# A change to a kernel

A Trainium2 kernel in raw Bass. Each change is traced through the code before it is run; then its result is given, and at the end why.

## The inputs

From the reference program:

~~~python
D_MODEL = 1024
BATCH = 1
SEQ = 512
DEPTH = 2
DEC_BATCH = 8
DEC_SEQ = 16
PAST_LEN = 256
CHUNK = 64
WINDOW = 128
WINDOW_CHUNKS = WINDOW // CHUNK
H_A = 8
KV_A = 2
G_A = H_A // KV_A
HD_A = 64
H_B = 8
Q_LORA = 384
KV_LORA = 256
NOPE_B = 64
ROPE_B = 32
HALF_B = ROPE_B // 2
V_B = 64
ROPE_THETA = 10000.0
N_BUCKETS = 32
MAX_DISTANCE = 128
D_FF = int(math.ceil(8 * D_MODEL / 3 / 256)) * 256
EPS = 1e-6
QBLOCK = 128
NEG = -1e30
SPLITS = [H_A * HD_A, KV_A * HD_A, KV_A * HD_A, Q_LORA, KV_LORA, ROPE_B, D_MODEL, D_MODEL]
D_IN = sum(SPLITS)
SPLIT_IDX = [int(i) for i in np.cumsum(SPLITS)[:-1]]
kernel_name = 'hybrid_swa_sink_mla_streaming_step'
_drawn_inputs = setup_inputs
def setup_inputs(seed: int = 0) -> dict:
    key = jax.random.key(seed)
    ks = jax.random.split(key, 24)
    def nrm(i, shape, scale):
        return jax.random.normal(ks[i], shape, jnp.float32) * scale
    wrows = min(WINDOW, PAST_LEN)
    return {
        'x_prompt': nrm(0, (BATCH, SEQ, D_MODEL), 1.0),
        'x_sample': nrm(1, (DEC_BATCH, DEC_SEQ, D_MODEL), 1.0),
        'cache_a_k': nrm(2, (DEPTH, DEC_BATCH, wrows, KV_A, HD_A), 1.0),
        'cache_a_v': nrm(3, (DEPTH, DEC_BATCH, wrows, KV_A, HD_A), 1.0),
        'cache_b_ckv': nrm(4, (DEPTH, DEC_BATCH, PAST_LEN, KV_LORA), 1.0),
        'cache_b_kpe': nrm(5, (DEPTH, DEC_BATCH, PAST_LEN, ROPE_B), 1.0),
        'rel_table': nrm(6, (N_BUCKETS, H_A), 0.5),
        'g_mix': 1.0 + nrm(7, (DEPTH, D_MODEL), 0.01),
        'w_in': nrm(8, (DEPTH, D_MODEL, D_IN), D_MODEL ** -0.5),
        'sink_a': nrm(9, (DEPTH, H_A), 0.5),
        'g_cq': 1.0 + nrm(10, (DEPTH, Q_LORA), 0.01),
        'w_uq': nrm(11, (DEPTH, Q_LORA, H_B * (NOPE_B + ROPE_B)), Q_LORA ** -0.5),
        'g_ckv': 1.0 + nrm(12, (DEPTH, KV_LORA), 0.01),
        'w_ukv': nrm(13, (DEPTH, KV_LORA, H_B * (NOPE_B + V_B)), KV_LORA ** -0.5),
        'w_oa': nrm(14, (DEPTH, H_A * HD_A, D_MODEL), (H_A * HD_A) ** -0.5),
        'w_ob': nrm(15, (DEPTH, H_B * V_B, D_MODEL), (H_B * V_B) ** -0.5),
        'w_out': nrm(16, (DEPTH, D_MODEL, D_MODEL), D_MODEL ** -0.5),
        'g_ffn': 1.0 + nrm(17, (DEPTH, D_MODEL), 0.01),
        'w_gate': nrm(18, (DEPTH, D_MODEL, D_FF), D_MODEL ** -0.5),
        'w_up': nrm(19, (DEPTH, D_MODEL, D_FF), D_MODEL ** -0.5),
        'w_down': nrm(20, (DEPTH, D_FF, D_MODEL), D_FF ** -0.5),
        'g_final': 1.0 + nrm(21, (D_MODEL,), 0.01),
    }
def setup_inputs(seed=0):
    import zlib
    import numpy as np
    out = dict(_drawn_inputs(seed))
    spreads = {}
    factors = {'g_mix': 5.52,
     'sink_a': 64.0,
     'g_cq': 8.0,
     'g_ckv': 5.74,
     'g_ffn': 5.419,
     'g_final': 30.078}
    for name, (base, spread) in spreads.items():
        noise = np.random.default_rng([zlib.crc32(name.encode()), seed]).standard_normal(out[name].shape)
        drawn = base * np.exp(spread * noise) if base else spread * noise
        out[name] = __import__('jax').numpy.asarray(drawn.astype(out[name].dtype))
    for name, factor in factors.items():
        out[name] = (out[name] * factor).astype(out[name].dtype)
    return out
~~~

## The kernel

This version passes the check below. Parts that the changes do not touch are left out, as marked.

~~~python
import math
from contextlib import ExitStack
import numpy as np
import concourse.bass as bass
from concourse import mybir
F32 = mybir.dt.float32
F32R = mybir.dt.float32r
ALU = mybir.AluOpType
ACT = mybir.ActivationFunctionType
AX = mybir.AxisListType
P = 128
D_MODEL, DEPTH = 1024, 2
# ... lines 13 to 23 left out
KD = D_MODEL // P
KQ, KC = Q_LORA // P, KV_LORA // P
# ... lines 26 to 30 left out
KEYS_A = SEEN + DEC_SEQ
KEYS_B = PAST + DEC_SEQ
REL = 192
FF_PASSES = [5, 4, 4, 4, 5]
FF_LEAD = 4
PAIRS = D_FF // P - FF_LEAD
KH = KD // 2
# ... lines 38 to 47 left out
UNIT_FF = UNIT_OUT + KD
UNIT_DOWN = UNIT_FF + 2 * FF_LEAD
UNITS = UNIT_DOWN + KD * len(FF_PASSES)
TILE_UQ = N_IN
UQ_TILES = 2 + H_B // 2
UQ_AT = [(0, 0), (0, KQ), (1, 0), (1, KQ), (2, 0), (2, KQ)]
TILE_UK = TILE_UQ + UQ_TILES
TILE_UV = TILE_UK + H_B // 2
TILE_MERGE = TILE_UV + N_QT
TILE_OUT = TILE_MERGE + 2 * KD
TILE_FF = TILE_OUT + KD
# ... lines 59 to 65 stand in the diff
RANGES = ((0, CUT), (CUT, T))
POOL_Y = (2, 5)
DVE_Y = ((0, 2), (3, 5), (6, 7), (7, 8))
CREDIT = 2
GROUP_A = 4
GROUPS_SA = DEC_BATCH // GROUP_A
J_A, J_SA, J_B, J_SB = 0, N_CHUNK, N_CHUNK + GROUPS_SA, N_CHUNK + GROUPS_SA + N_QT * H_B
# ... lines 73 to 76 left out
assert UNITS % 2 == 0 and TILES % 2 == 0 and UNIT_MERGE % 2 == 0
# ... lines 78 to 106 left out
    first = sum(FF_PASSES[:p]) - FF_LEAD if p else 0
# ... lines 108 to 153 left out
    def __init__(self, sem, per_layer, first=0):
        self.sem, self.per_layer, self.first, self.n, self.base = sem, per_layer, first, 0, None
# ... lines 156 to 171 left out
def build(nc, io):
    with ExitStack() as ctx:
# ... lines 174 to 182 left out
        def sem(name):
            return ctx.enter_context(nc.semaphore(name))
        xT = keep("xT", [P, KD, T])
        h_off = arena[0]
        h_hi, h_lo = keep("h_hi", [P, KD, T], F32R), keep("h_lo", [P, KD, T], F32R)
        w_raw = keep("w_raw", [P, 2, KD * P])
        w_hi, w_lo = keep("w_hi", [P, 2, KD * P], F32R), keep("w_lo", [P, 2, KD * P], F32R)
        ident, ones = keep("ident", [P, P]), keep("ones", [P, P])
        rope_cos, rope_sin, rope_sign = keep("rope_cos", [P, T]), keep("rope_sin", [P, T]), keep("rope_sign", [P, 1])
        rstd = keep("rstd", [P, T])
# ... lines 193 to 223 left out
        cq_raw = at("cq_raw", [P, KQ, T], F32, A0 + 4 * T * 4)
# ... lines 225 to 294 left out
        def part_source(i, o):
            if o in part_raw:
                return part_raw[o][:, :]
            unit, half = raw_part[o]
# ... lines 299 to 303 left out
        psS = ctx.enter_context(nc.psum_tensor("psS", [P, 2, 512], F32))
# ... lines 305 to 311 left out
        x_loaded = [sem(f"x_loaded{k}") for k in range(KD)]
# ... lines 313 to 317 left out
        w_loaded = [sem("w_loaded0"), sem("w_loaded1")]
        s_w_hi, s_w_lo, w_started = sem("w_hi_made"), sem("w_lo_made"), sem("unit_started")
        acc_full, s_evac = sem("acc_full"), sem("evacuated")
        s_h, s_xsum, s_csum = sem("h_ready"), sem("xsum_ready"), sem("csum_ready")
# ... lines 322 to 344 left out
        front_loaded, s_front_hi, s_front_lo = sem("front_loaded"), sem("front_hi_made"), sem("front_lo_made")
# ... lines 346 to 361 left out
        def window_bank(s, g):
            return psS[:, g, s * 2 * P:(s + 1) * 2 * P]
        def window_out(j):
            return slice(j % 2 * 2 * P, (j % 2 + 1) * 2 * P)
        def sample_cols(i):
            return slice(i * KEYS_A, (i + 1) * KEYS_A)
        def four_samples(t):
            return t[:, 0:GROUP_A * KEYS_A].rearrange("p (b n) -> p b n", b=GROUP_A)
        def score_bank(j):
            return psS[:, j % 2, :] if (j - J_B) % 4 < 2 else acc[:, 1, j % 2, :]
        def turned(j):
            return (pT if j >= J_SB or j % 4 < 2 else pT_far)[:, j % 2, :]
        def acc2(m):
            return acc[:, m % 2, :, 0:HALF]
# ... lines 376 to 379 left out
        def two(ap):
            return ap.rearrange("p (a b) -> p a b", a=2)
        def free3(ap):
            return ap.rearrange("p (a b) -> p a b", b=P)
        def wait_alone(engine, sem_, value):
            engine.wait_ge(sem_, value)
            engine.sem_inc(waits_counted, 1)
        block = ctx.enter_context(nc.Block())
        @block.sync
# ... lines 389 to 398 stand in the diff
                sp.wait_ge(s_w_hi, n - 1)
                sp.wait_ge(s_w_lo, n - 1)
                sp.dma_start(w_raw[:, slot, 0:cols], io["w"][n][:, 0:cols]).then_inc(w_loaded[slot], 16)
            def pair_converted(now, unit):
                sp.wait_ge(s_sum, 4 * now + (4 if unit == 0 else 3))
                sp.wait_ge(s_part_lo, max(OPERAND[now, A11], OPERAND[now, A12]) if unit == 0 else OPERAND[now, A22])
            def load_pair(l, i, unit):
                r = raw_of(i)
                sp.dma_start(raw[r][:, unit, :], io["w_pairs"][l * PAIRS + i][:, unit, :]).then_inc(pair_loaded[r][unit], 16)
            def loads(l, first, count):
                with sp.Fori(0, count // 2) as i:
                    for s in range(2):
                        load(l * UNITS + i * 2 + (first + s), s)
# ... lines 412 to 429 left out
            for l in range(DEPTH):
                for n in range(AHEAD_RAW + (2 if l == 0 else 0), AHEAD_RAW + 4):
                    load(l * UNITS + n, n % 2)
                sp.wait_ge(s_evac, l * TILES + (CREDIT + 1))
# ... lines 434 to 442 left out
                for n in range(N_IN + 2, UNIT_UQ + 3):
# ... lines 444 to 446 left out
                    if n == N_IN + 6:
                        wait_alone(sp, s_kpe, l + 1)
                        sp.wait_ge(s_evac, l * TILES + (CREDIT + N_IN))
# ... lines 450 to 454 left out
                for n in range(UNIT_UQ + 3, UNIT_GB + 2):
# ... lines 456 to 466 left out
                    if n == UNIT_GB:
                        sp.wait_ge(acc_full, l * TILES + TILE_UK)
                        sp.dma_start(kB[NOPE:QK_B, :, :], kpeT[NOPE:QK_B, 0:SEQ].unsqueeze(1).to_broadcast([ROPE, H_B, SEQ])
                                     ).then_inc(s_spread, 16)
                sp.wait_ge(s_evac, l * TILES + (CREDIT + TILE_MERGE))
# ... lines 472 to 516 left out
                for i in range(PAIRS):
                    for u in range(2):
                        if i == 0 or (i > 1 and turn_of(i - 1) is not None):
                            sp.wait_ge(s_w_hi, l * UNITS + (plain - 1 + u))
                            sp.wait_ge(s_w_lo, l * UNITS + (plain - 1 + u))
                        elif i == 1:
                            sp.wait_ge(acc_full, l * TILES + TILE_DOWN)
# ... lines 524 to 533 left out
            for part, (t0, t1) in enumerate(RANGES):
                for n, (a, b) in enumerate(DVE_Y):
                    sp.wait_ge(s_y, len(DVE_Y) * part + n + 1)
                    sp.dma_start(io["yT"][:, a:b, t0:t1], xT[:, a:b, t0:t1]).then_inc(y_out, 16)
# ... lines 538 to 541 left out
        def _(pool):
            pool.memset(eps[:, :], EPS).then_inc(consts_made, 1)
            def lows(first, count):
                with pool.Fori(0, count // 2) as i:
                    for s in range(2):
                        pool.wait_ge(s_w_hi, i * 2 + (first + s + 1))
# ... lines 548 to 550 left out
                        ins.then_inc(s_w_lo, 1)
            def low(n, cols=KD * P, tiles_done=None):
                pool.wait_ge(s_w_hi, n + 1)
                if tiles_done is None:
                    pool.wait_ge(w_started, n)
                else:
                    pool.wait_ge(acc_full, tiles_done)
                for a, b in ((0, cols // 2), (cols // 2, cols)):
                    ins = pool.tensor_tensor(w_lo[:, n % 2, a:b], w_raw[:, n % 2, a:b], w_hi[:, n % 2, a:b], ALU.subtract)
                ins.then_inc(s_w_lo, 1)
            def sums(l, i):
# ... lines 562 to 564 left out
                src = raw[raw_of(i)]
# ... lines 566 to 586 left out
            for part, (t0, t1) in enumerate(RANGES):
                pool.wait_ge(s_xg, KD + part)
                pool.wait_ge(spread_copied, part + 1)
                for k in POOL_Y:
                    pool.tensor_tensor(xT[:, k, t0:t1], xT[:, k, t0:t1], rstd[:, t0:t1], ALU.mult).then_inc(s_y_pool, 1)
        @block.scalar
        def _(act):
            sqr, sqt = Signal(s_sq, 5 + 2 * KD, KD), Signal(s_sqrt, 4)
            def high(l, k, i=None, each=0, cols=KD * P, tiles_done=None):
                slot, pair = k % 2, k // 2
                loaded = l * (16 * UNITS // 2) + 16 * (pair + 1)
                used = l * UNITS + k
                if i is not None:
                    loaded, used = loaded + i * (8 * each), used + i * each
                act.wait_ge(w_loaded[slot], loaded)
                if tiles_done is None:
                    act.wait_ge(w_started, used)
                else:
                    act.wait_ge(acc_full, l * TILES + tiles_done)
                act.activation(w_hi[:, slot, 0:cols], w_raw[:, slot, 0:cols], ACT.Copy).then_inc(s_w_hi, 1)
            made = [0]
            def part_high(l, i, o):
# ... lines 609 to 613 left out
                else:
                    unit = raw_part[o][0]
                    act.wait_ge(pair_loaded[raw_of(i)][unit], 16 * RAW_USE[now])
                if i > 0:
                    act.wait_ge(s_product, PRODUCT[now - 1, o])
                elif o == A11:
                    act.wait_ge(acc_full, l * TILES + TILE_FF)
                else:
                    act.wait_ge(acc_full, l * TILES + TILE_DOWN)
                act.activation(part_hi[o][:, :], part_source(i, o), ACT.Copy).then_inc(s_part_hi, 1)
            def next_high(n, c):
                act.activation(h_hi[:, c, :], xT[:, c, :], ACT.Copy, scale=g_norm[:, n, c:c + 1]).then_inc(s_hhi, 1)
            def p1_copy(l, i):
# ... lines 627 to 630 left out
                act.activation(half_p1[(i + 1) % 2][:, 0:HALF], bank_a[bank_set(i)], ACT.Copy).then_inc(s_p1, 1)
# ... lines 632 to 639 left out
            def act_high(l, i):
                act.wait_ge(s_times, l * PAIRS + i + 1)
                act.activation(two(act_hi[:, act_block(i), :]), halves(0), ACT.Copy).then_inc(s_ahi, 1)
            def norm_high(l, k):
                act.wait_ge(s_norm, (l * KH + k) * 2 + 1)
                act.activation(b11_hi[:, k, :], rows[k % 2][:, 0, :], ACT.Copy).then_inc(s_nhi, 1)
                act.wait_ge(s_norm, (l * KH + k) * 2 + 2)
                act.activation(two(b2_hi[:, k, :]), rows_of(rows, k, 1), ACT.Copy).then_inc(s_nhi, 1)
            def mixed_high(l, k):
                act.wait_ge(s_mixed, (l * KH + k) * 3 + 2)
                act.activation(two(t12_hi[:, k, :]), rows_of(mixed, k, 0), ACT.Copy).then_inc(s_nhi, 1)
                act.wait_ge(s_mixed, (l * KH + k) * 3 + 3)
                act.activation(two(t34_hi[:, k, :]), rows_of(mixed, k, 1), ACT.Copy).then_inc(s_nhi, 1)
            def lead_root(l):
# ... lines 654 to 658 left out
                act.activation(two(rstd[:, :]), psS[:, :, 0:HALF], ACT.Copy).then_inc(s_lead_copied, 1)
                high(l, UNIT_FF + 2)
            def lead_silu(l, t):
                act.wait_ge(s_evac, l * TILES + (CREDIT + TILE_FF + 2 * t + 1))
                act.activation(half_p1[0][:, :], half_p1[0][:, :], ACT.Silu).then_inc(s_silu, 1)
            def lead_high(l, t):
                act.wait_ge(s_evac, l * TILES + (CREDIT + TILE_FF + 2 * t + 2))
                act.activation(act_hi[:, t, :], half_p1[0][:, :], ACT.Copy).then_inc(s_ahi, 1)
# ... lines 667 to 696 left out
            def cycle(l, i):
# ... lines 698 to 702 left out
                if turn is not None:
                    high(l, UNIT_DOWN + KD * turn, cols=FF_PASSES[turn] * P)
                elif not last:
# ... lines 706 to 708 left out
                if turn is not None:
                    high(l, UNIT_DOWN + KD * turn + 1, cols=FF_PASSES[turn] * P, tiles_done=TILE_DOWN + KD * turn)
# ... lines 711 to 714 left out
                if turn is not None:
                    for c in range(2, KD):
                        high(l, UNIT_DOWN + KD * turn + c, cols=FF_PASSES[turn] * P)
                    part_high(l, i + 1, A11)
                if not last:
                    part_high(l, i + 1, S2)
                    part_high(l, i + 1, A12)
                    part_high(l, i + 1, S3)
                else:
                    p = len(FF_PASSES) - 1
                    high(l, UNIT_DOWN + KD * p, cols=FF_PASSES[p] * P)
# ... lines 726 to 760 stand in the diff
            act.wait_ge(consts_made, 2)
            def exps(l, j, parts, width, src, with_sink):
                act.wait_ge(s_maxed, l * JOBS + (j + 1))
                s = j % 2
                for i in range(parts):
                    last = act.activation(width(probs, s, i), src(i), ACT.Exp, bias=nm[:, s, i:i + 1],
                                          accum_out=den[:, s, i:i + 1])
# ... lines 768 to 770 left out
            def turn(l, j, pieces):
                act.wait_ge(s_turned, l * JOBS + (j + 1))
                for rows, cols in pieces:
                    last = act.activation((turned(j) if j >= J_B else pT[:, j % 2, :])[0:rows, cols], psT[0:rows, cols], ACT.Copy)
                last.then_inc(s_pT, 1)
            def out_copy(l, j, dst, src, seen=None):
                act.wait_ge(s_pv, l * JOBS + (j + 1 if seen is None else seen))
                act.activation(dst, src, ACT.Copy).then_inc(s_o, 1)
# ... lines 779 to 837 left out
            def jobs(l, first, last, exp, turn, out, lead):
                exp(l, first)
                for j in range(first, last):
                    if j + 1 < last:
                        exp(l, j + 1)
                    if j == first and lead == GATE_B:
                        high(l, gate_unit(lead) + 1)
# ... lines 845 to 851 left out
                    if gate_started(j) is not None:
                        high(l, gate_unit(gate_started(j)) + 1)
                out(l, last - 1)
                if gate_ended(last - 1) is not None:
                    sigmoid(l, gate_ended(last - 1))
            for l in range(DEPTH):
                sqr.layer(l)
                sqt.layer(l)
# ... lines 860 to 870 stand in the diff
                        sqr.fire(act.activation(sum_c[:, :], cq_raw[:, 0, :], ACT.Square))
                    elif m in (2, 3):
                        if m == 2:
                            act.wait_ge(s_cq_scaled, l * 2 + 2)
                        else:
                            act.wait_ge(s_evac, l * TILES + (CREDIT + m))
                        sqr.fire(act.activation(sq[:, (m - 1) % 2, :], cq_raw[:, m - 1, :], ACT.Square))
                    elif m == 4:
                        act.wait_ge(stat_done, l * 4 + 2)
                    if m in (4, 5):
                        act.wait_ge(s_evac, l * TILES + (CREDIT + m))
                        sqr.fire(act.activation(sum_c[:, :] if m == 4 else sq[:, 1, :], ckvT[:, m - 4, :], ACT.Square))
                    if m == 6:
                        root(l, 2, psU, rstd_c, KV_LORA)
                    if 2 < m < N_IN - 1:
                        high(l, m + AHEAD_HI)
                    if m == 4:
                        root(l, 1, psS, rstd_q, Q_LORA)
                for r in range(4):
                    act.wait_ge(s_vprep, l * 4 + (r + 1))
                    if r < 2:
                        act.activation(vwin[:, 4 * r:4 * r + 4, :], free3(bank[r]), ACT.Copy).then_inc(s_vprep_c, 1)
                    else:
                        act.activation(va_c[SEEN:KEYS_A, 4 * (r - 2):4 * (r - 1), :], free3(bank[r])[0:DEC_SEQ],
                                       ACT.Copy).then_inc(s_vprep_c, 1)
# ... lines 896 to 898 left out
                for t, (u, block_) in enumerate(UQ_AT):
                    if block_ == 0:
                        high(l, UNIT_UQ + u + 1)
                    if t >= 2:
                        act.wait_ge(acc_full, l * TILES + (TILE_UQ + t + 1))
# ... lines 904 to 906 left out
                for c in range(H_B // 2):
                    act.wait_ge(acc_full, l * TILES + (TILE_UK + c + 1))
                    act.activation(kB[0:NOPE, 2 * c + 1, :], acc[NOPE:P, c % 2, 0, :], ACT.Copy).then_inc(s_kcopy, 1)
# ... lines 910 to 912 left out
                for r in range(8):
# ... lines 914 to 922 left out
                    else:
                        if r == 4:
                            act.wait_ge(s_cvn_zero, l + 1)
                        act.activation(cvn[0:DEC_SEQ, 2 * (r - 4):2 * (r - 3), :],
                                       bank[r - 4][0:DEC_SEQ].rearrange("p (b n) -> p b n", b=2), ACT.Copy).then_inc(s_sprep_c, 1)
                jobs(l, J_SB, JOBS, exp_b, turn_b, out_b, GATE_SB)
                act.wait_ge(s_obs, l + 1)
                act.activation(obT[:, :, SEQ:T], free3(psS[:, 0, :]), ACT.Copy).then_inc(s_obs_c, 1)
                act.wait_ge(s_obs_c, l + 1)
                for k in range(8):
                    act.activation(o_hi[:, k, :], o_all[:, k, :], ACT.Copy).then_inc(s_ohi, 1)
# ... lines 934 to 940 left out
                for c in range(KD):
                    high(l, UNIT_OUT + c + AHEAD_HI)
                    act.wait_ge(s_evac, l * TILES + (CREDIT + TILE_OUT + c + 1))
                    if c >= 3:
                        act.wait_ge(s_h, l * 2 * KD + (KD + c - 1))
# ... lines 946 to 952 left out
                unit, tile = UNIT_DOWN + KD * p, TILE_DOWN + KD * p
                if True:
                    if l == DEPTH - 1:
# ... lines 956 to 958 left out
                        for c in range(KD):
                            if c < KD - 2:
                                high(l, unit + c + 2, cols=n_k * P)
                            for n, (t0, t1) in enumerate([(0, T)] if c < KD - 1 else [(0, CUT), (CUT, T)]):
                                if c < KD - 1:
                                    act.wait_ge(s_evac, l * TILES + (CREDIT + tile + c + 1))
# ... lines 965 to 973 left out
                    else:
                        for c in range(KD):
                            high(l, unit + c + 2, cols=(n if c < KD - 2 else KD) * P)
                            act.wait_ge(s_evac, l * TILES + (CREDIT + tile + c + 1))
                            if c >= 3:
                                act.wait_ge(s_h, l * 2 * KD + (2 * KD + c - 1))
# ... lines 980 to 984 left out
            def token_root(part):
                t0, t1 = RANGES[part]
                act.wait_ge(s_tokens, part + 1)
                act.activation(rstd5[:, t0 // P:t1 // P], psU[:, 1 - part, t0 // P:t1 // P], ACT.Sqrt, bias=eps[:, 0:1],
                               scale=1.0 / D_MODEL).then_inc(s_tok_root, 1)
                act.activation(xT[:, KD - 1, t0:t1], xT[:, KD - 1, t0:t1], ACT.Copy,
                               scale=g_norm[:, 2 * DEPTH, KD - 1:KD]).then_inc(s_xg, 1)
            def copy_spread(part):
                t0, t1 = RANGES[part]
                act.wait_ge(s_spread_again, part + 1)
                act.activation(rstd[:, t0:t1], acc[:, 0, part, 0:t1 - t0], ACT.Copy).then_inc(spread_copied, 1)
# ... lines 996 to 999 left out
            for part, (t0, t1) in enumerate(RANGES):
                for n, k in enumerate(POOL_Y):
                    act.wait_ge(s_y_pool, len(POOL_Y) * part + n + 1)
                    act.dma_start(io["yT"][:, k, t0:t1], xT[:, k, t0:t1]).then_inc(y_out, 16)
        @block.tensor
        def _(pe):
            def unit_ready(n):
                pe.wait_ge(s_w_lo, n + 1)
            def tile_free(m):
                pe.wait_ge(s_evac, m + 1)
# ... lines 1010 to 1014 left out
            def bias_table():
                pe.wait_ge(table_loaded, 32)
                pe.matmul(psU[0:8, 0, 0:REL], table[:, :], onehot[:, :], start=True, stop=True).then_inc(rel_done, 1)
# ... lines 1018 to 1081 left out
            def score_b(l, j):
                if j == J_B + 2:
                    pe.wait_ge(s_evac, l * TILES + (CREDIT + TILE_MERGE))
# ... lines 1085 to 1221 left out
            def pair(l, i, unit, tile_, hi, lo, n_k, last_wait=None):
# ... lines 1223 to 1229 left out
            def token_sums(src, first, last_, start, stop, half=1):
                for j in range(first, last_):
                    out = pe.matmul(psU[:, half, j:j + 1], src[:, j * P:(j + 1) * P], ones[:, 0:1], start=start and j == first,
                                    stop=stop, skip_group_check=True)
                return out
            def first_pair(l, unit, tile_, h_seen, sums):
                for s in range(2):
                    unit_ready(l * UNITS + (unit + s))
                    tile_free(l * TILES + (tile_ + s))
                    for k in range(KD):
# ... lines 1240 to 1242 left out
                        if s == 0 and k == KD - 1:
                            pe.wait_ge(s_lead_diag, l + 1)
                            for half in range(2):
                                last = pe.matmul(psS[:, half, 0:HALF], ones[:, :], lead_diag[:, half * HALF:(half + 1) * HALF],
                                                 start=True, stop=True)
                            last.then_inc(s_lead_spread, 1)
                        if s == 0:
                            pe.wait_ge(s_h, h_seen + (k + 1))
                        for w, x, s0, s1 in ((w_hi, h_hi, k == 0, False), (w_hi, h_lo, False, False), (w_lo, h_hi, False, k == KD - 1)):
                            for half in range(2):
                                last = pe.matmul(acc[:, s, half, 0:HALF], w[:, s, k * P:(k + 1) * P],
                                                 x[:, k, half * HALF:(half + 1) * HALF], start=s0, stop=s1)
                                if s0 and half == 0:
# ... lines 1256 to 1279 stand in the diff
                        if s0 and half == 0:
                            last.then_inc(w_started, 1)
# ... lines 1282 to 1295 stand in the diff
            def sum_of_cq(l):
                pe.wait_ge(s_csum, l * 2 + 1)
                pe.wait_ge(s_sqrt, l * 4 + 1)
                reduce_sum(sum_c, psS)
            def sum_of_ckv(l):
                pe.wait_ge(s_csum, l * 2 + 2)
                pe.wait_ge(rel_copied, 1)
                reduce_sum(sum_c, psU)
            def in_tile(l, m, between=None):
                unit_ready(l * UNITS + m)
                tile_free(l * TILES + m)
                passes(m, m % 2, [(k, h_hi[:, k, :], h_lo[:, k, :]) for k in range(KD)], True, None,
                       None if between is None else lambda: between(l))
            def passes(m, slot, blocks, starts, last_wait=None, between=None):
                for a, (bi, xh, xl) in enumerate(blocks):
# ... lines 1311 to 1315 left out
                    whi, wlo = w_hi[:, slot, bi * P:(bi + 1) * P], w_lo[:, slot, bi * P:(bi + 1) * P]
# ... lines 1317 to 1323 left out
                last.then_inc(acc_full, 1)
            def down(l, p):
                unit, tile_ = UNIT_DOWN + KD * p, TILE_DOWN + KD * p
# ... lines 1327 to 1334 left out
            def two_tiles(l, unit, tile_, n_k, seen, early):
                for s, blocks in ((0, range(n_k - 1)), (1, range(early)), (0, range(n_k - 1, n_k)), (1, range(early, n_k))):
# ... lines 1337 to 1350 left out
                    if blocks[-1] == n_k - 1:
                        last.then_inc(acc_full, 1)
            products = [0]
            def product(l, i, o):
# ... lines 1355 to 1358 left out
                out, xh, xl, cols, fresh = {
# ... lines 1360 to 1363 left out
                if o == A11 and i == 0:
                    pe.wait_ge(s_evac, l * TILES + (CREDIT + TILE_DOWN - 1))
# ... lines 1366 to 1368 left out
                elif o == A11 and now >= 2:
                    pe.wait_ge(s_silu_a, now - 1)
                    pe.wait_ge(s_last_two, now - 1)
                    if y == 0:
                        pe.wait_ge(s_evac, l * TILES + (CREDIT + TILE_DOWN + KD * sum(1 for j in range(i) if turn_of(j) is not None)))
                elif o == S1 and i == 0:
                    pe.wait_ge(s_evac, l * TILES + (CREDIT + TILE_DOWN))
# ... lines 1376 to 1379 left out
                elif o == A22:
                    pe.wait_ge(s_u3, now + 1)
                elif o == S4:
                    pe.wait_ge(s_c22, now + 1)
                pe.wait_ge(s_part_lo, OPERAND[now, o])
                for k in range(KH):
                    whi, wlo = part_hi[o][:, k * P:(k + 1) * P], part_lo[o][:, k * P:(k + 1) * P]
                    for w, x, s0, s1 in ((whi, xh, k == 0, False), (whi, xl, False, False), (wlo, xh, False, k == KH - 1)):
                        last = pe.matmul(out, w, x[:, k, cols], start=fresh and s0, stop=s1, skip_group_check=True)
                last.then_inc(s_product, 1)
            def last_tiles(l, unit, tile_, n_k):
                u, m = l * UNITS + unit, l * TILES + tile_
                unit_ready(u)
                tile_free(m)
                passes(tile_, unit % 2, [(k, act_hi[:, k, :], act_lo[:, k, :]) for k in range(n_k)], True)
                unit_ready(u + 1)
                tile_free(m + 1)
                s = (unit + 1) % 2
                for part, (t0, t1) in enumerate([(0, CUT), (CUT, T)]):
                    for k in range(n_k):
                        whi, wlo = w_hi[:, s, k * P:(k + 1) * P], w_lo[:, s, k * P:(k + 1) * P]
                        for w, x, s0, s1 in ((whi, act_hi, k == 0, False), (whi, act_lo, False, False),
                                             (wlo, act_hi, False, k == n_k - 1)):
                            last = pe.matmul(acc[:, (tile_ + 1) % 2, part, 0:t1 - t0], w, x[:, k, t0:t1], start=s0, stop=s1)
                    last.then_inc(s_part, 1)
# ... lines 1405 to 1411 stand in the diff
                in_tile(l, 6, sum_of_ckv)
                in_tile(l, 7)
                with pe.Fori(0, 2) as i:
                    pair(l, i, 8, 8, h_hi, h_lo, KD)
                pe.wait_ge(s_evac, T0 + (CREDIT + KQ + KC + 3))
                pe.wait_ge(s_sqrt, l * 4 + 3)
# ... lines 1418 to 1428 left out
                pe.wait_ge(s_evac, T0 + (CREDIT + N_IN))
# ... lines 1430 to 1447 left out
                for c in range(H_B // 2):
# ... lines 1449 to 1461 left out
                    last.then_inc(acc_full, 1)
                unit_ready(l * UNITS + (UNIT_UKV + 1))
                for t in range(N_QT):
# ... lines 1465 to 1475 left out
                    last.then_inc(acc_full, 1)
# ... lines 1477 to 1559 left out
        def _(dve):
# ... lines 1561 to 1589 left out
            def fill(l, m):
                dve.wait_ge(acc_full, l * TILES + (m + 1))
            def split(src, hi, lo, s):
                then(chain, dve.tensor_copy(hi, src))
                then(s, dve.tensor_tensor(lo, src, hi, ALU.subtract))
            dve.memset(ones[:, :], 1.0).then_inc(consts_made, 1)
            dve.wait_ge(consts_made, 2)
            for n in range(CREDIT):
                dve.memset(nm[:, 0, n:n + 1], 0.0).then_inc(s_evac, 1)
# ... lines 1599 to 1629 stand in the diff
            assert count == PROLOGUE_CHAIN
            chain.first = count
            dve.wait_ge(const_loaded, 16 * 8)
            def invert(l, k, t, alone=False):
                dve.wait_ge(s_sqrt, l * 4 + (k + 1))
                then(chain, dve.reciprocal(t[:, :], t[:, :]), alone)
            def add_square(l, k, i, total, s):
# ... lines 1637 to 1640 left out
            def window_step(l, a, b):
                if a is not None:
                    s, lo = a % 2, CHUNK if a == 0 else 0
                    dve.wait_ge(s_scored, l * JOBS + (a // 2 * 2 + 2 if a < J_SA else a + 1))
                    if a < J_SA:
                        n, v, sink = 4, free3(probs[:, s, :])[:, :, lo:], sink_p[:, l, :]
                        for g in range(KV_A):
                            q = slice(2 * g, 2 * g + 2)
# ... lines 1649 to 1669 left out
                if b is not None:
# ... lines 1671 to 1673 left out
                    cols = P - lo if b < J_SA else KEYS_A
# ... lines 1675 to 1732 left out
            def part_low(l, i, o):
# ... lines 1734 to 1736 left out
                dve.tensor_tensor(part_lo[o][:, :], part_source(i, o), part_hi[o][:, :], ALU.subtract).then_inc(s_part_lo, 1)
# ... lines 1738 to 1757 left out
            def last_two(l, i):
# ... lines 1759 to 1762 left out
                dve.tensor_tensor(four[:, 1:3, :], banks_bd[bank_set(i)], two(half_p1[(i + 1) % 2][:, :]), ALU.add).then_inc(s_last_two, 1)
# ... lines 1764 to 1782 left out
            def mix_rows(l, k):
                n, src, dst = (l * KH + k) * 3, rows[k % 2], mixed[k % 2]
# ... lines 1785 to 1787 left out
                dve.tensor_tensor(dst[:, :, :].rearrange("p (a b) t -> p b a t", b=2)[:, 0],
                                  src[:, :, :].rearrange("p (a b) t -> p b a t", b=2)[:, 1], src[:, 0:2, :], ALU.subtract).then_inc(s_mixed, 1)
                dve.wait_ge(s_mixed, n + 1)
                dve.tensor_tensor(dst[:, 1, :], src[:, 3, :], dst[:, 0, :], ALU.subtract).then_inc(s_mixed, 1)
                dve.wait_ge(s_mixed, n + 2)
                dve.tensor_tensor(dst[:, 3, :], src[:, 2, :], dst[:, 1, :], ALU.subtract).then_inc(s_mixed, 1)
            def norm_low(l, k):
                dve.wait_ge(s_nhi, nhi_count(l, k, 1))
                dve.tensor_tensor(b11_lo[:, k, :], rows[k % 2][:, 0, :], b11_hi[:, k, :], ALU.subtract).then_inc(s_nlo, 1)
                dve.wait_ge(s_nhi, nhi_count(l, k, 2))
                dve.tensor_tensor(two(b2_lo[:, k, :]), rows_of(rows, k, 1), two(b2_hi[:, k, :]), ALU.subtract).then_inc(s_nlo, 1)
            def mixed_low(l, k):
                dve.wait_ge(s_mixed, (l * KH + k) * 3 + 3)
                dve.wait_ge(s_nhi, nhi_count(l, k, 3))
                dve.tensor_tensor(two(t12_lo[:, k, :]), rows_of(mixed, k, 0), two(t12_hi[:, k, :]), ALU.subtract).then_inc(s_nlo, 1)
                dve.wait_ge(s_nhi, nhi_count(l, k, 4))
                dve.tensor_tensor(two(t34_lo[:, k, :]), rows_of(mixed, k, 1), two(t34_hi[:, k, :]), ALU.subtract).then_inc(s_nlo, 1)
# ... lines 1805 to 1810 left out
            def lead_weight(l, n):
                unit, slot = l * UNITS + UNIT_FF + n, (UNIT_FF + n) % 2
                dve.wait_ge(s_w_hi, unit + 1)
                dve.wait_ge(w_started, unit)
                dve.tensor_tensor(w_lo[:, slot, :], w_raw[:, slot, :], w_hi[:, slot, :], ALU.subtract).then_inc(s_w_lo, 1)
# ... lines 1816 to 1922 left out
            for l in range(DEPTH):
# ... lines 1924 to 1927 left out
                for j in range(2):
                    dve.wait_ge(s_evac, l * TILES + (CREDIT + j + 1))
# ... lines 1930 to 2018 left out
                with dve.Fori(0, KD // 2) as i:
# ... lines 2020 to 2022 left out
                    for cc in range(2):
                        pair = tmp[2 * cc:2 * cc + 2]
                        dve.wait_ge(gates_in[cc], l * (16 * KD) + i * 32 + 32)
                        for q in range(2):
                            dve.wait_ge(acc_full, l * TILES + i * 4 + (TILE_MERGE + 2 * cc + q + 1))
# ... lines 2028 to 2053 left out
                tile_, unit = TILE_DOWN + KD * p, UNIT_DOWN + KD * p
# ... lines 2055 to 2103 left out
def _weight_units(w_in, w_uq, w_ukv, w_oa, w_ob, w_out, w_gate, w_up, w_down):
# ... lines 2105 to 2108 left out
    for l in range(DEPTH):
        n = l * UNITS
        wi = w_in[l].reshape(KD, P, -1)
        cols = [cut[3] + P * j + np.arange(P) for j in range(KQ)] + [cut[4] + P * j + np.arange(P) for j in range(KC)]
# ... lines 2113 to 2129 left out
        for (u, first), w in zip(UQ_AT, tiles):
# ... lines 2131 to 2158 left out
        for count in FF_PASSES:
# ... lines 2160 to 2209 left out
    io = {k: nc.dram_tensor(f"in_{k}", v.shape, F32, kind="ExternalInput").ap() for k, v in arrays.items()}
# ... lines 2211 to 2233 left out
~~~

## The check

Each version is built for the chip and then run in the instruction-level simulator with its race detector on. The run must end, and the outputs must be finite and agree with the reference within bounds. A version can fail by a data race, a semaphore race, a deadlock, NaN or inf, wrong values, a read of memory that it has not written, or a refusal by the build. The simulator fills memory that was never written with NaN and refuses most reads of bytes that still belong to an earlier tile.

## Change 1, to the kernel above

~~~diff
--- before.py
+++ after.py
@@ -59,7 +59,6 @@
 TILE_DOWN = TILE_FF + 2 * FF_LEAD
 TILES = TILE_DOWN + KD * len(FF_PASSES)
 AHEAD_RAW, AHEAD_HI = 4, 2
-LEAD = 5
 FRONT = KD // 2 * P
 WARM_UP = 11
 CUT = 3 * P
@@ -389,10 +388,11 @@
         def _(sp):
             sp.dma_start(w_raw[:, 0, 0:FRONT], io["w"][0][:, 0:FRONT]).then_inc(front_loaded, 16)
             sp.dma_start(g_norm[:, :, :], io["g_norm"]).then_inc(g_loaded, 16)
+            sp.dma_start(xT[:, 1, :], io["xT"][:, 1, :]).then_inc(x_loaded[1], 16)
             sp.dma_start(w_raw[:, 0, FRONT:KD * P], io["w"][0][:, FRONT:KD * P]).then_inc(w_loaded[0], 16)
+            for k in (4, 6, 7):
+                sp.dma_start(xT[:, k, :], io["xT"][:, k, :]).then_inc(x_loaded[k], 16)
             sp.dma_start(w_raw[:, 1, :], io["w"][1]).then_inc(w_loaded[1], 16)
-            for k in range(KD // 2, KD):
-                sp.dma_start(xT[:, k, :], io["xT"][:, k, :]).then_inc(x_loaded[k], 16)
             sp.dma_start(table[:, :], io["rel_table"]).then_inc(table_loaded, 16)
             sp.dma_start(onehot[:, :], io["onehot"]).then_inc(table_loaded, 16)
             def load(n, slot, cols=KD * P):
@@ -726,35 +726,45 @@
                     high(l, UNIT_DOWN + KD * p + 1, cols=FF_PASSES[p] * P, tiles_done=TILE_DOWN + KD * p)
                     silu_second(l, i)
                     act_high(l, i)
-            def root(l, k, src, dst, n, unit=None):
+            def root_table(l, k):
                 if l * 4 + k > 0:
                     act.wait_ge(s_warm, l * 4 + k)
                 act.activation(warm[:, :], eps[:, :], ACT.Sqrt).then_inc(s_warm, 1)
+            def raw_tile(l, j):
+                act.wait_ge(acc_full, l * TILES + (j + 1))
+                act.activation(two(cq_raw[:, j, :]), acc2(j), ACT.Copy).then_inc(s_evac, 1)
+            def root(l, k, src, dst, n, unit=None):
+                root_table(l, k)
                 if unit is not None:
                     high(l, unit)
+                root_of(l, k, src, dst, n)
+            def root_of(l, k, src, dst, n):
                 act.wait_ge(stat_done, l * 4 + (k + 1))
                 sqt.fire(act.activation(two(dst[:, :]), src[:, :, 0:HALF], ACT.Sqrt, bias=eps[:, 0:1], scale=1.0 / n))
-            for k in range(KD // 2):
+            for k in (0, 2, 3, 5):
                 act.dma_start(xT[:, k, :], io["xT"][:, k, :]).then_inc(x_loaded[k], 16)
-            def first_hi(n):
-                act.wait_ge(w_loaded[n], 16)
-                act.activation(w_hi[:, n, :], w_raw[:, n, :], ACT.Copy).then_inc(s_w_hi, 1)
+            def first_hi(n, front):
+                cols = slice(0, FRONT) if front else slice(FRONT, KD * P)
+                act.activation(w_hi[:, n, cols], w_raw[:, n, cols], ACT.Copy).then_inc(s_front_hi if front else s_w_hi, 1)
             def first_square(k):
                 act.activation(sq_all[:, k, :], xT[:, k, :], ACT.Square).then_inc(s_sq, 1)
             act.wait_ge(front_loaded, 16)
-            act.activation(w_hi[:, 0, 0:FRONT], w_raw[:, 0, 0:FRONT], ACT.Copy).then_inc(s_front_hi, 1)
+            first_hi(0, True)
             act.wait_ge(g_loaded, 16)
             for k in range(KD):
                 if k == KD // 2 - 1:
                     act.wait_ge(w_loaded[0], 16)
-                    act.activation(w_hi[:, 0, FRONT:KD * P], w_raw[:, 0, FRONT:KD * P], ACT.Copy).then_inc(s_w_hi, 1)
-                if k == LEAD:
-                    first_hi(1)
+                    first_hi(0, False)
                 act.wait_ge(x_loaded[k], 16)
                 act.activation(h_hi[:, k, :], xT[:, k, :], ACT.Copy, scale=g_norm[:, 0, k:k + 1]).then_inc(s_hhi, 1)
-                if k >= 4:
-                    first_square(k - 4)
-            for k in range(KD - 4, KD):
+            act.wait_ge(w_loaded[1], 16)
+            first_hi(1, True)
+            first_hi(1, False)
+            for k in range(KD):
+                if k == 2:
+                    act.wait_ge(s_w_lo, 2)
+                    act.wait_ge(acc_full, 1)
+                    high(0, AHEAD_HI)
                 first_square(k)
             act.wait_ge(rel_done, 1)
             act.activation(rel_row[:, :], psU[0:8, 0, 0:REL], ACT.Copy).then_inc(rel_copied, 1)
@@ -860,11 +870,17 @@
                 for m in range(N_IN):
                     if m == 0:
                         act.wait_ge(acc_full, l * TILES + 1)
-                        high(l, AHEAD_HI)
-                        for j in range(2):
-                            act.wait_ge(acc_full, l * TILES + (j + 1))
-                            act.activation(two(cq_raw[:, j, :]), acc2(j), ACT.Copy).then_inc(s_evac, 1)
-                        root(l, 0, psS, rstd, D_MODEL, 1 + AHEAD_HI)
+                        if l > 0:
+                            high(l, AHEAD_HI)
+                        act.activation(two(cq_raw[:, 0, :]), acc2(0), ACT.Copy).then_inc(s_evac, 1)
+                        if l > 0:
+                            raw_tile(l, 1)
+                            root(l, 0, psS, rstd, D_MODEL, 1 + AHEAD_HI)
+                        else:
+                            root_table(l, 0)
+                            high(l, 1 + AHEAD_HI)
+                            raw_tile(l, 1)
+                            root_of(l, 0, psS, rstd, D_MODEL)
                         high(l, 2 + AHEAD_HI)
                     elif m == 1:
                         act.wait_ge(s_cq_scaled, l * 2 + 1)
@@ -1256,24 +1272,24 @@
                                     last.then_inc(w_started, 1)
                     last.then_inc(acc_full, 1)
             def lead_block(l, s, k, h_seen):
-                first = l == 0 and s == 0
+                if l > 0:
+                    if k == 0:
+                        unit_ready(l * UNITS + s)
+                    if s == 0:
+                        pe.wait_ge(s_h, h_seen + (k + 1))
+                elif k == 0:
+                    pe.wait_ge(s_front_hi, s + 1)
+                elif k == KD // 2:
+                    unit_ready(s)
                 if k == 0:
-                    if not first:
-                        unit_ready(l * UNITS + s)
                     tile_free(l * TILES + s)
-                if first and k == 0:
-                    pe.wait_ge(s_front_hi, 1)
-                if first and k == KD // 2:
-                    unit_ready(0)
-                if first:
+                if l == 0 and s == 0:
                     pe.wait_ge(s_hhi, k + 1)
-                elif s == 0:
-                    pe.wait_ge(s_h, h_seen + (k + 1))
                 for w, x, s0, s1 in ((w_hi, h_hi, k == 0, False), (w_hi, h_lo, False, False), (w_lo, h_hi, False, k == KD - 1)):
-                    if first and x is h_lo:
+                    if l == 0 and s == 0 and x is h_lo:
                         pe.wait_ge(s_h, k + 1)
-                    if first and w is w_lo and k == 0:
-                        pe.wait_ge(s_front_lo, 1)
+                    if l == 0 and k == 0 and w is w_lo:
+                        pe.wait_ge(s_front_lo, s + 1)
                     for half in range(2):
                         last = pe.matmul(acc[:, s, half, 0:HALF], w[:, s, k * P:(k + 1) * P],
                                          x[:, k, half * HALF:(half + 1) * HALF], start=s0, stop=s1)
@@ -1282,14 +1298,11 @@
                 if k == KD - 1:
                     last.then_inc(acc_full, 1)
             def lead_pair(l, h_seen):
-                lag = LEAD if l == 0 else KD
-                for k in range(KD + lag):
-                    if l == 0 and k == KD - 1:
-                        bias_table()
-                    if k >= lag:
-                        lead_block(l, 1, k - lag, h_seen)
-                    if k < KD:
-                        lead_block(l, 0, k, h_seen)
+                for s in range(2):
+                    for k in range(KD):
+                        if l == 0 and s == 1 and k == KD - 1:
+                            bias_table()
+                        lead_block(l, s, k, h_seen)
             def sum_of_x(l):
                 pe.wait_ge(s_xsum, l * 2 + 1)
                 reduce_sum(sum_x, psS)
@@ -1405,7 +1418,9 @@
             for l in range(DEPTH):
                 T0 = l * TILES
                 lead_pair(l, l * 2 * KD)
-                in_tile(l, 2, sum_of_x)
+                if l == 0:
+                    sum_of_x(l)
+                in_tile(l, 2, sum_of_x if l > 0 else None)
                 in_tile(l, 3)
                 in_tile(l, 4, sum_of_cq)
                 in_tile(l, 5)
@@ -1599,31 +1614,27 @@
                 dve.wait_ge(s_evac, n + 1)
             dve.wait_ge(g_loaded, 16)
             count = 0
-            def first_lo(n):
-                dve.wait_ge(s_w_hi, n + 1)
-                dve.tensor_tensor(w_lo[:, n, :], w_raw[:, n, :], w_hi[:, n, :], ALU.subtract).then_inc(s_w_lo, 1)
+            def first_lo(n, front):
+                dve.wait_ge(s_front_hi if front else s_w_hi, n + 1)
+                cols = slice(0, FRONT) if front else slice(FRONT, KD * P)
+                dve.tensor_tensor(w_lo[:, n, cols], w_raw[:, n, cols], w_hi[:, n, cols],
+                                  ALU.subtract).then_inc(s_front_lo if front else s_w_lo, 1)
             def first_add(k):
                 dve.wait_ge(s_sq, k + 1)
                 if k > 1:
                     dve.wait_ge(dve_chain, k - 1)
                 a = dve.tensor_tensor(sum_x[:, :], sq_all[:, 0, :] if k == 1 else sum_x[:, :], sq_all[:, k, :], ALU.add)
                 a.then_inc(s_xsum if k == KD - 1 else dve_chain, 1)
-            dve.wait_ge(s_front_hi, 1)
-            dve.tensor_tensor(w_lo[:, 0, 0:FRONT], w_raw[:, 0, 0:FRONT], w_hi[:, 0, 0:FRONT], ALU.subtract).then_inc(s_front_lo, 1)
+            first_lo(0, True)
             for k in range(KD):
                 if k == KD // 2 - 1:
-                    dve.wait_ge(s_w_hi, 1)
-                    dve.tensor_tensor(w_lo[:, 0, FRONT:KD * P], w_raw[:, 0, FRONT:KD * P], w_hi[:, 0, FRONT:KD * P],
-                                      ALU.subtract).then_inc(s_w_lo, 1)
-                if k == LEAD:
-                    first_lo(1)
+                    first_lo(0, False)
                 dve.wait_ge(s_hhi, k + 1)
                 dve.scalar_tensor_tensor(h_lo[:, k, :], xT[:, k, :], g_norm[:, 0, k:k + 1], h_hi[:, k, :],
                                          ALU.mult, ALU.subtract).then_inc(s_h, 1)
-                if k >= 6:
-                    first_add(k - 5)
-                    count += 1
-            for k in range(3, KD):
+            first_lo(1, True)
+            first_lo(1, False)
+            for k in range(1, KD):
                 first_add(k)
                 count += k < KD - 1
             dve.wait_ge(s_h, KD)
~~~

### Trace

1. Hunks in order.
 - `LEAD` is removed.
 - SP prologue: a load of `xT[:, 1]` is added, which ACT issued before. Blocks 4, 6, 7 now precede the load of `w_raw[:, 1]`. The semaphores are `x_loaded[k]`, `w_loaded[0]` and `w_loaded[1]`.
 - ACT: `root` is split into `root_table` and `root_of`, and `raw_tile` is added. ACT now loads x blocks 0, 2, 3, 5. `first_hi(n, front)` converts halves. Unit 1 is converted after all of h_hi. All squares follow, with `high(0, AHEAD_HI)` before square 2.
 - ACT, layer loop, m == 0: layer 0 skips `high(l, 2)` and puts `high(0, 3)` between the evacuations of tiles 0 and 1.
 - PE `lead_block` and `lead_pair`: no interleaving. Unit 1 uses `s_front_hi` and `s_front_lo` at 2. `bias_table()` runs before s=1, k=7.
 - PE layer loop: for l == 0, `sum_of_x` runs before `in_tile(2)`.
 - DVE: `first_lo(n, front)` by halves. All `first_add` calls come after both lows.

2. Input loads. SP issues x blocks 1, 4, 6, 7 and ACT issues 0, 2, 3, 5. Together these are 0 to 7, once each, with 16 on each `x_loaded[k]`. ACT waits `x_loaded[k], 16` before each h_hi, and DVE reads xT only after `s_hhi >= k + 1`. No block is missed or counted twice.

3. Does PE read weights before they exist? FRONT = 4 * 128 columns, which is blocks 0 to 3.
 - For s=0, k=0, PE waits `s_front_hi >= 1`, `s_evac >= 1`, `s_hhi >= 1`, then `s_h >= 1` for h_lo and `s_front_lo >= 1` for w_lo. At k=4, `unit_ready(0)` waits `s_w_lo >= 1`. That comes from `first_lo(0, False)`, itself behind `s_w_hi >= 1`, so both back halves are made. At k=7 it has waited `s_hhi >= 8` and `s_h >= 8`.
 - For s=1, k=0, it waits `s_front_hi >= 2` and `s_front_lo >= 2`, and at k=4 `s_w_lo >= 2`. The h blocks were already waited for during s=0 on the same queue.
 - Every operand has its wait. Each front semaphore has a single incrementing engine (ACT for hi, DVE for lo), so neither count is ambiguous.

4. ACT conversions. `first_hi(0, False)` stands at k = 3 behind `act.wait_ge(w_loaded[0], 16)`, and both halves of unit 1 stand behind `act.wait_ge(w_loaded[1], 16)`. `s_w_hi` reaches 1, then 2. The count keeps one increment per unit, because fronts go to `s_front_hi`.

5. Can `high(0, 2)` overwrite something still in use? It writes w_hi slot 0 from w_raw slot 0.
 - Its inner waits: k=2, slot 0, pair 1, so `w_loaded[0] >= 32` and `w_started >= 2`.
 - Readers of the old w_hi slot 0 are DVE's `first_lo(0, ...)` and PE's unit 0. The added `act.wait_ge(s_w_lo, 2)` covers DVE, whose queue is in order. `act.wait_ge(acc_full, 1)` covers PE, since the increment is on tile 0's last matmul.
 - The new w_raw bytes come from SP's `load(2, 0)`, which waits `s_w_hi >= 1` and `s_w_lo >= 1`. Both back-half operations follow the front ones on their queues, so the old bytes are consumed. The 32 cannot be met early, because that load is issued only after the first 16 was seen through `s_w_hi`.
 Safe on all three sides.

6. Semaphore order on `s_w_lo`: DVE gives 1 and 2, and Pool gives the next ones. The Pool low for unit 2 waits `s_w_hi >= 3`, which only `high(0, 2)` supplies, and that was issued after `s_w_lo >= 2`. So a Pool increment cannot stand in for a DVE one. `Pool lows` also needs w_lo slot 0 free. `s_w_hi >= 3` carries `acc_full >= 1`, so unit 0's matmuls are done. The lines inside `lows` are partly left out.

7. Does the early part deadlock? ACT, before square 2, needs `s_w_lo >= 2`, `acc_full >= 1` and `w_started >= 2`.
 - DVE reaches `first_lo(1, False)` with waits on `s_hhi` up to 8 and `s_front_hi >= 2`, `s_w_hi >= 2`. All of these are issued by ACT before the squares. DVE no longer mixes in any `first_add`.
 - PE finishes tile 0 from those, and starts unit 1 with `tile_free(1)`, `s_evac >= 2`, from DVE's two memsets.
 - SP's `load(2, 0)` needs only counts of 1.
 So ACT goes on, squares 2 to 7 run, `s_sq` reaches 8, DVE adds, and `first_add(7)` raises `s_xsum` to 1.
 - PE at s=1, k=7 runs `bias_table()`, which waits `table_loaded >= 32` from SP loads with no wait. Then ACT's `rel_done` wait is met. It targets psU, not acc, so the open tile 1 group is untouched.

8. The crossing in the layer loop: ACT at m=0 copies tile 0 (`s_evac` = 3), runs `root_table(0, 0)`, then `high(0, 3)` waits `w_started >= 3`. That is the first matmul of `in_tile(2)`. PE there first needs `s_xsum >= 1` (step 7), then `s_w_lo >= 3` from Pool after `s_w_hi >= 3`, and `s_evac >= 3`. All these precede ACT's wait, so no cycle forms. Had `high(0, 2)` remained in the loop as well, `s_w_hi` would run one ahead; `if l > 0` stops that. The sequence is 3, 4, 5 for units 2, 3, 4, and m=3 adds unit 5 as before.
 `raw_tile(0, 1)` then gives `s_evac` = 4 for `in_tile(3)`. Its read of acc[:, 1] runs beside PE writing acc[:, 0], which is different PSUM banks; the Trainium skill's PSUM page makes collisions a matter of the same bank and quadrant. PE cannot enter acc[:, 1] until the copy has completed.

9. Is slot 1 free for `high(0, 3)`? `w_started >= 3` means unit 2's first matmul completed. The TensorE page of the Trainium skill says matmuls start and complete in program order, so unit 1's reads are over. DVE's reads of slot 1 ended with `s_w_lo >= 2`, already waited. The raw bytes have `w_loaded[1] >= 32`.

10. Sum and root. `sum_of_x(0)` writes psS after sum_x is complete. Nothing else in printed code holds psS at that point. `root_of` waits `stat_done >= 1`, and the next psS writer, `sum_of_cq`, waits `s_sqrt >= 1`. `in_tile(2, None)` passes `between` as None, which the function handles. For l > 0, the old sequence stays: high 2, both copies, root with high 3.

11. DVE counts. New `first_add` k = 1 to 7 adds `count` for k = 1 to 6, so 6. The old one gave 2 in the loop plus 4 afterwards, also 6, so `assert count == PROLOGUE_CHAIN` holds. The waits `dve_chain >= k - 1` order each read of sum_x. `Signal(s_sq, ..., KD)` still matches eight squares.

12. Aliasing of `sq_all` with arena buffers is in lines left out. cq_raw[:, 0] was written without an `s_xsum` wait in the old code too, while DVE could still be adding, so the placement gains no new overlap from this order. Any `LEAD` use outside the diff is not printed.

13. Weighing: no fault is found. The riskiest new access is ACT's early write of w_hi slot 0 for unit 2, closed by `act.wait_ge(s_w_lo, 2)` with `act.wait_ge(acc_full, 1)`. The new wait on `w_started >= 3` before tile 1's evacuation also resolves. The forecast is that the version passes.

Verdict before the run: it passes the check (chance of passing: 88 in 100).

### Result

The version passed the check. It also gave the right result on a Trainium2 chip.

## Why change 1 passed

A near version failed with a semaphore race:

~~~text
SemaphoreRace: Pool (I-1337) increments semaphore 119:w_lo_made from 2 to 3 and is not ordered after SP (I-179)'s wait for it >= 2, which can be met by DVE (I-15421) (incremented it to 2) and also by this update: on hardware the wait may pass after either.
~~~

From that version to this one:

~~~diff
--- before.py
+++ after.py
@@ -763,4 +763,5 @@
             for k in range(KD):
                 if k == 2:
+                    act.wait_ge(s_w_lo, 2)
                     act.wait_ge(acc_full, 1)
                     high(0, AHEAD_HI)
~~~

The delicate place is unit 2's early conversion, `high(0, AHEAD_HI)`, now issued before square 2. It raises `s_w_hi` to 3, which lets Pool raise `s_w_lo` from 2 to 3.

SP's wait for 2 is likely the one in `load(3, 1)`, `sp.wait_ge(s_w_lo, n - 1)`. It must mean that DVE has finished unit 1, because the load overwrites `w_raw` slot 1.

Before the change, unit 1's first matmul stood behind `unit_ready(l * UNITS + s)`, so `w_started >= 2` implied `s_w_lo >= 2`. Now that matmul needs only the front half, and `unit_ready(s)` comes at `k == KD // 2`. Neither `w_started >= 2` nor `acc_full >= 1` then covers DVE's `first_lo(1, False)`.

The line `act.wait_ge(s_w_lo, 2)` restores the order: DVE's second increment, then ACT's conversion, then Pool's increment. The near version lacks only this line. Its message says that SP's wait may be met by DVE's update or by Pool's. With Pool's, slot 1 could be reloaded while DVE still subtracts (not run). The rule comes from the message; the ordering chain comes from the code.

The trace in hindsight. The forecast was right. Step 6 decided it: "a Pool increment cannot stand in for a DVE one", through ACT's wait for 2 before the conversion. It did not name SP's wait in `load(3, 1)`, which the near version's message likely points at, nor that `w_started >= 2` had lost its cover. One clause is false: step 12's "the placement gains no new overlap from this order". Before the change, `first_add(1)` stood on DVE's queue ahead of the eighth `s_h` increment, which tile 0 needs, so it came before the write of `cq_raw[:, 0]`; now it follows `first_lo(1, False)`, and no printed wait orders it before that write.

Steps 8 and 9 rest on left-out lines of `passes` for `w_started >= 3`; step 6 rests on the left-out call of `lows`. Step 12 leaves the aliasing of `sq_all` unseen. The pass settles these doubts for the check, and the chip run gave the right result.

To carry over. When a wait on a whole unit is split into halves, check which later waits had relied on it. If two engines raise one semaphore, see that for each wait on it, a later engine's increment that the wait does not count is ordered after the wait or after the increments that the wait counts.
